# A change to a kernel

A Trainium2 kernel in Tile for eight cores. Each change is traced through the code before it is run; then its result is given, and at the end why.

## The inputs

From the reference program:

~~~python
D_MODEL = 1024
BATCH = 1
SEQ = 2048
DEPTH = 1
CHUNK = 64
Q_BLOCK = 128
EPS = 1e-6
D_MIX = D_MODEL
M_HEADS = 4
M_WIDTH = D_MIX // 2
M_HEAD_DIM = M_WIDTH // M_HEADS
CONV_WIDTH = 4
A_HEADS = 4
A_WIDTH = D_MIX - M_WIDTH
A_HEAD_DIM = A_WIDTH // A_HEADS
A_QK_DIM = A_HEAD_DIM // 2
IN_SIZES = (2 * M_WIDTH, M_WIDTH, M_WIDTH, M_HEADS, M_HEADS, A_WIDTH, A_WIDTH, A_WIDTH)
IN_COLS = sum(IN_SIZES)
IN_SPLITS = tuple(int(s) for s in np.cumsum(IN_SIZES)[:-1])
N_GROUPS = 4
EXPERTS_PER_GROUP = 8
N_EXPERTS = N_GROUPS * EXPERTS_PER_GROUP
TOP_K = 2
D_EXPERT = D_MODEL // 2
MOE_BLOCK = 256
kernel_name = 'hymba_mlstm_diffattn_hmoe_block'
_drawn_inputs = setup_float32
def setup_float32(seed: int = 0) -> dict:
    key = jax.random.key(0)
    ks = jax.random.split(key, 24)
    nrm = jax.random.normal
    f32 = jnp.float32
    L = DEPTH
    gain = lambda k, n: 1.0 + 0.01 * nrm(k, (L, n), f32)
    return {
        'x': nrm(ks[0], (BATCH, SEQ, D_MODEL), f32),
        'norm1_w': gain(ks[1], D_MODEL),
        'w_in': nrm(ks[2], (L, D_MODEL, IN_COLS), f32) * D_MODEL ** -0.5,
        'b_igate': 0.1 * nrm(ks[3], (L, M_HEADS), f32),
        'b_fgate': jnp.linspace(3.0, 6.0, M_HEADS, dtype=f32)[None, :] + 0.1 * nrm(ks[4], (L, M_HEADS), f32),
        'conv_w': nrm(ks[5], (L, CONV_WIDTH, 2 * M_WIDTH), f32) * CONV_WIDTH ** -0.5,
        'conv_b': 0.01 * nrm(ks[6], (L, 2 * M_WIDTH), f32),
        'm_norm_w': gain(ks[7], M_HEAD_DIM),
        'q_norm_w': gain(ks[8], A_QK_DIM),
        'k_norm_w': gain(ks[9], A_QK_DIM),
        'lambda_q1': 0.1 * nrm(ks[10], (L, A_QK_DIM), f32),
        'lambda_k1': 0.1 * nrm(ks[11], (L, A_QK_DIM), f32),
        'lambda_q2': 0.1 * nrm(ks[12], (L, A_QK_DIM), f32),
        'lambda_k2': 0.1 * nrm(ks[13], (L, A_QK_DIM), f32),
        'a_norm_w': gain(ks[14], A_HEAD_DIM),
        'w_out': nrm(ks[15], (L, D_MIX, D_MODEL), f32) * D_MIX ** -0.5,
        'norm2_w': gain(ks[16], D_MODEL),
        'w_group': nrm(ks[17], (L, D_MODEL, N_GROUPS), f32) * D_MODEL ** -0.5,
        'b_group': 0.01 * nrm(ks[18], (L, N_GROUPS), f32),
        'w_expert': nrm(ks[19], (L, D_MODEL, N_EXPERTS), f32) * D_MODEL ** -0.5,
        'b_expert': 0.01 * nrm(ks[20], (L, N_EXPERTS), f32),
        'w_gate': nrm(ks[21], (L, N_EXPERTS, D_MODEL, D_EXPERT), f32) * D_MODEL ** -0.5,
        'w_up': nrm(ks[22], (L, N_EXPERTS, D_MODEL, D_EXPERT), f32) * D_MODEL ** -0.5,
        'w_down': nrm(ks[23], (L, N_EXPERTS, D_EXPERT, D_MODEL), f32) * D_EXPERT ** -0.5,
    }
def setup_float32(seed=0):
    import zlib
    import numpy as np
    out = dict(_drawn_inputs(seed))
    spreads = {}
    factors = {'b_igate': 64.0,
     'conv_b': 4.506,
     'm_norm_w': 3.869,
     'q_norm_w': 5.106,
     'k_norm_w': 4.231,
     'lambda_q1': 5.857,
     'a_norm_w': 4.498,
     'norm2_w': 3.208,
     'b_group': 5.835,
     'b_expert': 4.807}
    for name, (base, spread) in spreads.items():
        noise = np.random.default_rng([zlib.crc32(name.encode()), seed]).standard_normal(out[name].shape)
        drawn = base * np.exp(spread * noise) if base else spread * noise
        out[name] = __import__('jax').numpy.asarray(drawn.astype(out[name].dtype))
    for name, factor in factors.items():
        out[name] = (out[name] * factor).astype(out[name].dtype)
    return out
def setup_inputs():
    return {k: jnp.asarray(v).astype(jnp.bfloat16) for k, v in setup_float32(0).items()}
~~~

## The kernel

This version passes the check below. Parts that the changes do not touch are left out, as marked.

~~~python
import math
from contextlib import ExitStack
import concourse.bass as bass
from concourse import mybir
A = mybir.AluOpType
AF = mybir.ActivationFunctionType
AX = mybir.AxisListType
F32 = mybir.dt.float32
BF = mybir.dt.bfloat16
F16 = mybir.dt.float16
I32 = mybir.dt.int32
U32 = mybir.dt.uint32
GROUPS = [list(range(8))]
# ... lines 14 to 19 stand in the diff
def kernel(tc, ins, outs):
    nc = tc.nc
    V, S, G, T = nc.vector, nc.scalar, nc.gpsimd, nc.tensor
    dma = nc.sync.dma_start
    out = outs[0]
    pid = nc.partition_id()
    head = pid // 2
    def dump(name, ap, shape, dt=F32):
        if DBG:
            d = nc.dram_tensor("dbg_" + name, list(shape), dt, kind="Internal")
            dma(out=d[tuple(slice(None) for _ in shape)], in_=ap)
    xall = [nc.dram_tensor(f"xall{a}", [1024, 1024], BF, kind="Internal") for a in range(2)]
    pc = [nc.dram_tensor(f"pc{a}", [1024, 1024], BF, kind="Internal") for a in range(2)]
    es = ExitStack()
    with es:
        per = es.enter_context(tc.sbuf_pool(name="per", bufs=1))
        ps = es.enter_context(tc.psum_pool(name="ps", bufs=2))
        sm = es.enter_context(tc.sbuf_pool(name="sm", bufs=2))
        def pst(tag, shape, dt=F32):
            return ps.tile(shape, dt, name="ps_" + tag, tag=tag)
        identf = per.tile([128, 128], F32, name="identf")
        G.memset(identf[:], 0.0)
        G.affine_select(out=identf[:], in_=identf[:], compare_op=A.not_equal, fill=1.0, base=0, pattern=[[-1, 128]], channel_multiplier=1)
        identb = per.tile([128, 128], BF, name="identb")
        V.tensor_copy(identb[:], identf[:])
        identh = per.tile([128, 128], F16, name="identh")
        V.tensor_copy(identh[:], identf[:])
# ... lines 47 to 51 left out
        G.affine_select(out=us[:], in_=onesf[:], compare_op=A.is_gt, fill=0.0, base=0, pattern=[[1, 128]], channel_multiplier=-1)
        cmask = per.tile([128, 4, 128], BF, name="cmask")
        G.memset(cmask[:], 0.0)
        G.affine_select(out=cmask[:], in_=cmask[:], compare_op=A.is_ge, fill=NEG, base=0, pattern=[[0, 4], [1, 128]], channel_multiplier=-1)
# ... lines 56 to 62 left out
        G.iota(iota8[:], pattern=[[1, 8]], base=0, channel_multiplier=0, allow_small_or_imprecise_dtypes=True)
        zer16 = per.tile([128, 128], F32, name="zer16")
        V.memset(zer16[:], 0.0)
        pidf = per.tile([128, 1], F32, name="pidf")
        V.tensor_copy(pidf[:], iota8[:, bass.ds(pid, 1)])
        i88 = per.tile([128, 4], F32, name="i88")
        V.tensor_scalar(out=i88[:], in0=iota8[:, 0:4], scalar1=8.0, scalar2=None, op0=A.mult)
        pg4 = per.tile([128, 4], F32, name="pg4")
        V.tensor_scalar(out=pg4[:], in0=i88[:], scalar1=pidf[:], scalar2=None, op0=A.add)
        usm1 = per.tile([128, 128], F16, name="usm1")
        V.tensor_scalar(out=usm1[:], in0=us[:], scalar1=-1.0, scalar2=None, op0=A.add)
        def rsqrt_into(outt, x, scale, eps, n):
            t = sm.tile([128, 16], F32, name="rst", tag="rst")
            V.tensor_scalar(out=t[:, 0:n], in0=x, scalar1=scale, scalar2=eps, op0=A.mult, op1=A.add)
            G.tensor_tensor(out=outt, in0=t[:, 0:n], in1=mhalf[:, 0:n], op=A.pow)
        def run(*gens):
            for g in gens:
                for _ in g:
                    pass
        def step(g, n=1):
            for _ in range(n):
                next(g, None)
        ENG = {mybir.EngineType.PE, mybir.EngineType.DVE, mybir.EngineType.Activation, mybir.EngineType.Pool}
# ... lines 86 to 91 left out
        V.tensor_copy(oh16[:], identf[0:16, 0:16].unsqueeze(2).to_broadcast([16, 16, 128]))
        x = ins["x"][0]
        xts = []
        def load_x(i):
            t = pb2.tile([128, 1024], BF, name="xin", tag="xin", bufs=6)
            dma(out=t[:], in_=x[i * 128:(i + 1) * 128, :])
            xts.append(t)
        load_x(0)
        vr = per.tile([28, 128], BF, name="vr")
        dma(out=vr[0:8, :], in_=ins["norm1_w"][0].rearrange("(k p) -> k p", p=128))
        wv = ins["w_in"][0].rearrange("(k p) n -> p k n", p=128)
        wA = pP.tile([128, 8, 386], BF, name="wA")
        wG = pP.tile([128, 8, 8], BF, name="wG")
        wB = pP.tile([128, 8, 256], BF, name="wB")
        dma(out=wA[:, :, 0:64], in_=wv[:, :, bass.ds(pid * 64 + 2056, 64)])
        dma(out=wA[:, :, 64:128], in_=wv[:, :, bass.ds(pid * 64 + 2568, 64)])
        dma(out=wG[:], in_=wv[:, :, 2048:2056])
        dma(out=wA[:, :, 130:258], in_=wv[:, :, bass.ds(head * 128 + 3080, 128)])
        dma(out=wA[:, :, 258:322], in_=wv[:, :, bass.ds(pid * 64 + 1024, 64)])
        dma(out=wA[:, :, 322:386], in_=wv[:, :, bass.ds(pid * 64 + 1536, 64)])
        for i in range(1, 4):
            load_x(i)
        dma(out=wB[:, :, 0:128], in_=wv[:, :, bass.ds(head * 128, 128)])
        dma(out=wB[:, :, 128:256], in_=wv[:, :, bass.ds(head * 128 + 512, 128)])
        bqk = pP.tile([128, 2, 64], BF, name="bqk")
        dma(out=bqk[:, 0, :], in_=ins["q_norm_w"][0].partition_broadcast(128))
        dma(out=bqk[:, 1, :], in_=ins["k_norm_w"][0].partition_broadcast(128))
        dma(out=vr[16:20, :], in_=ins["conv_w"][0][:, bass.ds(head * 128, 128)])
        dma(out=vr[20:24, :], in_=ins["conv_w"][0][:, bass.ds(head * 128 + 512, 128)])
        dma(out=vr[24:25, :], in_=ins["conv_b"][:, bass.ds(head * 128, 128)])
        dma(out=vr[25:26, :], in_=ins["conv_b"][:, bass.ds(head * 128 + 512, 128)])
        dma(out=vr[8:16, :], in_=ins["norm2_w"][0].rearrange("(k p) -> k p", p=128))
        dma(out=vr[26:27, :], in_=ins["m_norm_w"][:, :])
        dma(out=vr[27:28, :], in_=ins["a_norm_w"][:, :])
        for i in range(4, 16):
            load_x(i)
        bgt = per.tile([128, 2, 4], BF, name="bgt")
        dma(out=bgt[:, 0, :], in_=ins["b_igate"][0].partition_broadcast(128))
        dma(out=bgt[:, 1, :], in_=ins["b_fgate"][0].partition_broadcast(128))
        lamv = pP.tile([128, 4, 64], BF, name="lamv")
        for k, nme in enumerate(["lambda_q1", "lambda_k1", "lambda_q2", "lambda_k2"]):
            dma(out=lamv[:, k, :], in_=ins[nme][0].partition_broadcast(128))
        brb = per.tile([128, 36], BF, name="brb")
        dma(out=brb[:, 0:4], in_=ins["b_group"][0].partition_broadcast(128))
        dma(out=brb[:, 4:36], in_=ins["b_expert"][0].partition_broadcast(128))
        w2b = per.tile([128, 1024], BF, name="w2b")
        dma(out=w2b[:], in_=ins["norm2_w"][0].partition_broadcast(128))
        wrb = per.tile([128, 8, 36], BF, name="wrb")
        dma(out=wrb[:, :, 0:4], in_=ins["w_group"][0].rearrange("(k p) n -> p k n", p=128))
        dma(out=wrb[:, :, 4:36], in_=ins["w_expert"][0].rearrange("(k p) n -> p k n", p=128))
        xo = per.tile([128, 2, 1024], BF, name="xo")
        for a in range(2):
            dma(out=xo[:, a, :], in_=x[bass.ds(pid * 128 + a * 1024, 128), :])
        eg, eu, ed = {}, {}, {}
        def load_expert(pool, g, which="gu", gate=False):
            for nme, key, dct in (("g", "w_gate", eg), ("u", "w_up", eu)):
                if nme in which:
                    t = pool.tile([128, 8, 512], BF, name=f"e{nme}{g}")
                    if gate:
                        G.tensor_copy(t[0:1, 0, 0:1], rcv[1][0:1, 0, 0:1])
                    dma(out=t[:], in_=ins[key][0][bass.ds(pid + 8 * g, 1)].rearrange("e (k p) f -> p (e k) f", p=128))
                    dct[g] = t
        def load_down(pool, g):
            td = pool.tile([128, 4, 1024], BF, name=f"ed{g}")
            dma(out=td[:], in_=ins["w_down"][0][bass.ds(pid + 8 * g, 1)].rearrange("e (k p) f -> p (e k) f", p=128))
            ed[g] = td
        x1 = [per.tile([128, 1024], F32, name=f"x1{a}") for a in range(2)]
        zt = x1[0][:, 0:512].bitcast(BF)
        V.memset(x1[0][:, 0:512], 0.0)
        vc = per.tile([128, 28], F32, name="vc")
        pv = pst("tp", [128, 28], BF)
        T.transpose(pv[:, 0:8], vr[0:8, :], identb[0:8, 0:8])
        V.tensor_copy(vc[:, 0:8], pv[:, 0:8])
        w1s = per.tile([128, 8], F32, name="w1s")
        V.tensor_scalar(out=w1s[:], in0=vc[:, 0:8], scalar1=32.0, scalar2=None, op0=A.mult)
# ... lines 167 to 176 left out
        def small_vectors():
            pv = pst("tp", [128, 28], BF)
            T.transpose(pv[:, 0:28], vr[0:28, :], identb[0:28, 0:28])
# ... lines 180 to 185 left out
            V.tensor_reduce(out=lsum[:], in_=lp[:], axis=AX.X, op=A.add)
            S.activation(out=lexp[:], in_=lsum[:], func=AF.Exp)
            V.scalar_tensor_tensor(out=neglam[:], in0=lexp[:, 1:2], scalar=-(0.8 - 0.6), in1=lexp[:, 0:1], op0=A.add, op1=A.subtract)
            V.tensor_copy(gb[:].unsqueeze(2), bgt[:, :, bass.ds(head, 1)])
            V.tensor_copy(brt[:], brb[:])
            for kt in range(8):
                G.tensor_scalar(out=wr[:, kt, :], in0=wrb[:, kt, :], scalar1=vc[:, 8 + kt:9 + kt], scalar2=None, op0=A.mult)
        oh8 = pP.tile([8, 4, 128], F16, name="oh8")
        oh8s = pP.tile([8, 4], F32, name="oh8s")
        V.tensor_reduce(out=oh8s[:], in_=identf[0:8, 0:8].rearrange("p (j h) -> p j h", h=2), axis=AX.X, op=A.add)
        V.tensor_copy(oh8[:], oh8s[:].unsqueeze(2).to_broadcast([8, 4, 128]))
# ... lines 197 to 199 left out
        mm = pB.tile([128, 16, 2, 65], F16, name="mm")
# ... lines 201 to 207 left out
        def stage_x(g):
            xTg = pb2.tile([128, 8, 512], BF, name="xT", tag="xT")
            xT.append(xTg)
            for j in range(4):
                i = 4 * g + j
                pt = pst("tp", [128, 8, 128], BF)
                for kt in range(8):
                    T.transpose(pt[:, kt, :], xts[i][:, kt * 128:(kt + 1) * 128], identb[:])
                (V.tensor_copy if j % 2 == 0 else S.copy)(xTg[:, :, j * 128:(j + 1) * 128], pt[:])
                junk = pb2.tile([128, 1024], BF, name="junk", tag="junk")
                S.activation(out=junk[:], in_=xts[i][:], func=AF.Square, accum_out=ss[:, i:i + 1])
# ... lines 219 to 221 left out
            G.tensor_tensor(out=rs[:, 4 * g:4 * g + 4], in0=t4[:], in1=mhalf[:, 0:4], op=A.pow)
            rhl = pb2.tile([128, 4, 2], F16, name="rhl", tag="rhl")
            V.tensor_copy(rhl[:, :, 0], rs[:, 4 * g:4 * g + 4])
            V.tensor_tensor(out=rhl[:, :, 1], in0=rs[:, 4 * g:4 * g + 4], in1=rhl[:, :, 0], op=A.subtract)
            rbs[g] = rhl
        def stage_proj(g):
# ... lines 228 to 230 left out
            for j in range(4):
                i = 4 * g + j
                pa = pst("mm", [128, 386])
# ... lines 234 to 240 left out
                S.copy(qk[:, j, :], pa[:, 0:130])
                V.tensor_scalar(out=vx[:, i, 0:128], in0=pa[:, 130:258], scalar1=rs[:, i:i + 1], scalar2=None, op0=A.mult)
                V.tensor_scalar(out=mm[:, i, :, 0:64], in0=pa[:, 258:386].rearrange("p (a f) -> p a f", a=2), scalar1=rs[:, i:i + 1], scalar2=None, op0=A.mult)
            V.tensor_tensor(out=gt[:, 4 * g:4 * g + 4, :], in0=qk[:, :, 128:130], in1=rs[:, 4 * g:4 * g + 4].unsqueeze(2).to_broadcast([128, 4, 2]), op=A.mult)
        def stage_qk(g):
# ... lines 246 to 275 left out
            pt = pst("tp", [128, 2, 512], F16)
# ... lines 277 to 281 left out
            pt = pst("tp", [128, 512], F16)
# ... lines 283 to 313 left out
        def attn_max(g, tag="mm"):
# ... lines 315 to 325 left out
            pt = pst("tp", [128, 512], F16)
# ... lines 327 to 372 left out
        for kt in range(8):
            V.tensor_scalar(out=whi[:, kt, :], in0=wA[:, kt, :], scalar1=w1s[:, kt:kt + 1], scalar2=None, op0=A.mult)
            V.scalar_tensor_tensor(out=wlo[:, kt, :], in0=wA[:, kt, 0:130], scalar=w1s[:, kt:kt + 1], in1=whi[:, kt, 0:130], op0=A.mult, op1=A.subtract)
        for kt in range(8):
# ... lines 377 to 400 left out
        V.scalar_tensor_tensor(out=fab[:], in0=gif[:, 1, :], scalar=-1.0, in1=gif[:, 1, :], op0=A.mult, op1=A.min)
        fe = pB.tile([128, 16], F32, name="fe")
        S.activation(out=fe[:], in_=fab[:], func=AF.Exp)
        fl = pB.tile([128, 16], F32, name="fl")
        S.activation(out=fl[:], in_=fe[:], func=AF.Ln, bias=1.0)
        V.scalar_tensor_tensor(out=gif[:, 1, :], in0=gif[:, 1, :], scalar=0.0, in1=fl[:], op0=A.min, op1=A.subtract)
# ... lines 407 to 413 left out
        V.tensor_tensor_scan(out=bi[:], data0=gr[:, 1, :], data1=zer16[0:16, :], initial=0.0, op0=A.add, op1=A.add)
# ... lines 415 to 418 left out
        V.tensor_scalar(out=R3[:, 2, :], in0=bi[:], scalar1=off[:], scalar2=None, op0=A.add)
        V.tensor_tensor(out=R3[:, 0, :], in0=gr[:, 0, :], in1=R3[:, 2, :], op=A.subtract)
        cm = pB.tile([16, 128], F32, name="cm")
        V.tensor_tensor_scan(out=cm[:], data0=R3[:, 0, :], data1=R3[:, 0, :], initial=0.0, op0=A.max, op1=A.max)
# ... lines 423 to 428 left out
        V.tensor_tensor_scan(out=mrw[:, 1:17], data0=trow[:], data1=trow[:], initial=0.0, op0=A.max, op1=A.max)
# ... lines 430 to 433 left out
        V.tensor_scalar(out=R3[:, 1, :], in0=cm[:], scalar1=mpc[:], scalar2=None, op0=A.max)
        nml = pB.tile([16, 2, 128], F16, name="nml")
        V.tensor_scalar(out=nml[:, 0, :], in0=R3[:, 1, :], scalar1=-1.0, scalar2=None, op0=A.mult)
        V.scalar_tensor_tensor(out=nml[:, 1, :], in0=R3[:, 1, :], scalar=-1.0, in1=nml[:, 0, :], op0=A.mult, op1=A.subtract)
# ... lines 438 to 448 left out
        V.tensor_scalar(out=ab[:], in0=tok[:, 0, :], scalar1=LSC, scalar2=None, op0=A.add)
        ge = pB.tile([128, 4, 16], F32, name="ge")
        V.tensor_tensor(out=ge[:, 0, :], in0=tok[:, 0, :], in1=mbc[:, 1:17], op=A.subtract)
        V.scalar_tensor_tensor(out=ge[:, 1, :], in0=mbc[:, 0:16], scalar=LSC, in1=tok[:, 1, :], op0=A.add, op1=A.subtract)
        V.tensor_tensor(out=ge[:, 2, :], in0=mbc[:, 0:16], in1=mbc[:, 1:17], op=A.subtract)
        V.scalar_tensor_tensor(out=ge[:, 3, :], in0=tok[:, 2, :], scalar=-1.0, in1=tok[:, 1, :], op0=A.mult, op1=A.subtract)
        V.tensor_scalar(out=ge[:, 3, :], in0=ge[:, 3, :], scalar1=85.0, scalar2=None, op0=A.min)
        gx = pB.tile([128, 4, 16], F32, name="gx")
        S.activation(out=gx[:], in_=ge[:], func=AF.Exp)
# ... lines 458 to 469 left out
        for a in range(2):
            for k in range(8):
                dma(out=pc[a][k * 128:(k + 1) * 128, :], in_=zt)
        pM = es.enter_context(tc.sbuf_pool(name="pM", bufs=1))
        pd2 = es.enter_context(tc.sbuf_pool(name="pd2", bufs=2))
        esC = ExitStack()
        pC = esC.enter_context(tc.sbuf_pool(name="pC", bufs=2))
        wo = pC.tile([128, 8, 1024], BF, name="wo", bufs=1)
        dma(out=wo[:], in_=ins["w_out"][0].rearrange("(k p) n -> p k n", p=128))
        attn(0)
        Chs = []
        def mlstm(g):
            pk = pst("tp", [128, 4, 128], F16)
# ... lines 483 to 486 left out
            S.copy(ktok[:], pk[:])
            wvt = pb2.tile([128, 4, 65], F16, name="wvt", tag="wvt")
            V.tensor_tensor(out=wvt[:], in0=mm[:, 4 * g:4 * g + 4, 0, :], in1=gx[:, 0, 4 * g:4 * g + 4].unsqueeze(2).to_broadcast([128, 4, 65]), op=A.mult)
            pu = pst("mm", [128, 4, 65])
            for j in range(4):
                T.matmul(pu[:, j, :], lhsT=ktok[:, j, :], rhs=wvt[:, j, :], start=True, stop=True)
            for j in range(4):
# ... lines 494 to 500 left out
                S.copy(Ch[:], C[:])
                Chs.append((Ch, C))
            pd = pst("s", [128, 4, 128])
            T.matmul(pd[:].rearrange("p a b -> p (a b)"), lhsT=identb[:], rhs=cmask[:].rearrange("p a b -> p (a b)"), start=True, stop=False, skip_group_check=True)
# ... lines 505 to 508 left out
            for j in range(4):
                S.activation(out=D[:, j, :], in_=pd[:, j, :], func=AF.Exp, bias=ab[:, 4 * g + j:4 * g + j + 1])
            pS = pst("s", [128, 4, 128])
# ... lines 512 to 516 left out
            pn = pst("mm", [128, 4, 65])
            for j in range(4):
                T.matmul(pn[:, j, :], lhsT=Pm[:, j, :], rhs=mm[:, 4 * g + j, 0, :], start=True, stop=True)
            nt = pb2.tile([128, 4, 65], F32, name="nt", tag="nt", bufs=1)
            pi = pst("s", [128, 4, 65])
# ... lines 522 to 529 left out
            V.tensor_tensor(out=ni[:, j0:4, :], in0=pi[:, j0:4, :], in1=gx[:, 1, 4 * g + j0:4 * g + 4].unsqueeze(2).to_broadcast([128, n, 65]), op=A.mult)
# ... lines 531 to 538 left out
            S.activation(out=tg_[:], in_=mm[:, 4 * g:4 * g + 4, 1, 0:64], func=AF.Tanh, scale=0.5)
            hh = pb2.tile([128, 4, 64], F32, name="hh", tag="hh", bufs=1)
            V.tensor_tensor(out=hh[:], in0=nt[:, :, 0:64], in1=rc[:].unsqueeze(2).to_broadcast([128, 4, 64]), op=A.mult)
# ... lines 542 to 546 left out
        h2 = [per.tile([128, 1024], BF, name=f"h2{a}") for a in range(2)]
        rt = [per.tile([128, 8], F32, name=f"rt{a}") for a in range(2)]
        rall = per.tile([128, 2, 8, 8], F32, name="rall")
# ... lines 550 to 553 left out
        def exchange_in(a):
            with tc.collective(replica_groups=GROUPS, shared_outs=[rcv[a][:]], sems=1) as cc:
                inc = cc.remote_dma_broadcast_einops(rcv[a][:], snd[a][:], remote_sem=cc.sems[0], rearrange="R p S f -> S p R f")
                cc.wait_inc(cc.sems[0], inc, acquire=[rcv[a][:]])
        cst = {}
        def c1(a):
            rv = rcv[a][:].rearrange("p (h c) f -> p h c f", c=2)
            of = pC.tile([128, 4, 128], F32, name="of", tag="of", bufs=1)
            sqa = pC.tile([128, 2, 512], F32, name="sqa", tag="c4", bufs=1)
            s8 = pC.tile([128, 8], F32, name="s8c", tag="s8")
            S.activation(out=sqa[:, 0].rearrange("p (h c f) -> p h c f", h=4, c=2), in_=rv[:, :, :, 128:192], func=AF.Square)
            V.scalar_tensor_tensor(out=of[:], in0=rv[:, :, 1, 0:128], scalar=neglam[:], in1=rv[:, :, 0, 0:128], op0=A.mult, op1=A.add)
            S.activation(out=sqa[:, 1].rearrange("p (h f) -> p h f", h=4), in_=of[:], func=AF.Square)
            for k in range(2):
                V.tensor_reduce(out=s8[:, 4 * k:4 * k + 4], in_=sqa[:, k].rearrange("p (h f) -> p h f", h=4), axis=AX.X, op=A.add)
            rn = pC.tile([128, 8], F32, name="rnc", tag="rn")
            rsqrt_into(rn[:], s8[:], 1.0 / 128, EPS, 8)
            yield
            hc = pC.tile([128, 1024], F16, name="hc", tag="hc", bufs=1)
            V.tensor_tensor(out=hc[:, 0:512].rearrange("p (h c f) -> p h c f", h=4, c=2), in0=rv[:, :, :, 128:192],
                            in1=rn[:, 0:4].unsqueeze(2).unsqueeze(3).to_broadcast([128, 4, 2, 64]), op=A.mult)
            V.tensor_tensor(out=hc[:, 512:1024].rearrange("p (h f) -> p h f", h=4), in0=of[:],
                            in1=rn[:, 4:8].unsqueeze(2).to_broadcast([128, 4, 128]), op=A.mult)
            cst[a] = hc
        def c23(a):
            hc = cst[a]
            pt = pst("tp", [128, 8, 128], F16)
            for kt in range(8):
                T.transpose(pt[:, kt, :], hc[:, kt * 128:(kt + 1) * 128], identh[:])
            hT = pC.tile([128, 8, 128], F16, name="hT", tag="hT", bufs=1)
            S.activation(out=hT[:, 0:4, :], in_=pt[:, 0:4, :], func=AF.Copy, scale=vc[:, 26:27])
            V.tensor_scalar(out=hT[:, 4:8, :], in0=pt[:, 4:8, :], scalar1=wan[:], scalar2=None, op0=A.mult)
            yield
# ... lines 587 to 589 left out
            def x1t(hf):
                pt = pst("s", [128, 4, 128])
                for k in range(4):
                    kt = hf * 4 + k
                    T.transpose(pt[:, k, :], x1[a][:, kt * 128:(kt + 1) * 128], identf[:])
                S.copy(x1T[:, hf * 4:hf * 4 + 4, :], pt[:])
            for n in range(2):
                px = pst("mm", [128, 512])
# ... lines 598 to 601 left out
                S.activation(out=junk[:, ns], in_=x1[a][:, ns], func=AF.Square, accum_out=s2[:, n:n + 1])
                if n == 0:
                    yield
            x1t(0)
            yield
# ... lines 607 to 616 left out
            yield
            pl = pst("mm", [128, 36])
# ... lines 619 to 631 left out
            S.activation(out=ee[:], in_=gp[:, 0:4], func=AF.Exp, bias=nm[:], accum_out=sg[:])
# ... lines 633 to 635 left out
            V.tensor_scalar(out=ohg[:], in0=i88[:], scalar1=g8[:], scalar2=None, op0=A.is_equal)
            el = pC.tile([128, 4, 8], F32, name="el", tag="el")
            V.tensor_tensor(out=el[:], in0=lg[:].rearrange("p (g e) -> p g e", g=4), in1=ohg[:].unsqueeze(2).to_broadcast([128, 4, 8]), op=A.mult)
            e8 = pC.tile([128, 8], F32, name="e8", tag="e8")
            V.tensor_reduce(out=e8[:], in_=el[:].rearrange("p g e -> p e g"), axis=AX.X, op=A.add)
# ... lines 641 to 643 left out
            V.tensor_tensor(out=dd[:], in0=t8[:, 1:2], in1=t8[:, 0:1], op=A.subtract)
            S.activation(out=dd[:], in_=dd[:], func=AF.Exp)
            j8 = pC.tile([128, 8], U32, name="j8", tag="j8")
            V.max_index(out=j8[:], in_max=t8[:], in_values=e8[:])
            V.tensor_scalar(out=rt[a][:, 0:2], in0=j8[:, 0:2], scalar1=g8[:], scalar2=None, op0=A.add)
            dv = pC.tile([128, 1], F32, name="dv", tag="dv")
            V.scalar_tensor_tensor(out=dv[:], in0=dd[:], scalar=1.0, in1=sg[:], op0=A.add, op1=A.mult)
            V.reciprocal(rt[a][:, 2:3], dv[:])
            V.tensor_tensor(out=rt[a][:, 3:4], in0=rt[a][:, 2:3], in1=dd[:], op=A.mult)
            exchange_rt(a)
            exchange_h2(a, 1)
        def exchange_h2(a, n):
            ns = slice(n * 512, (n + 1) * 512)
            xo_v = xall[a][:, ns].rearrange("(r p) d -> p r d", r=8)
            with tc.collective(replica_groups=GROUPS, shared_outs=[xall[a][:, ns]], sems=1) as cc:
                inc = cc.remote_dma_broadcast_einops(xo_v, h2[a][:, ns], remote_sem=cc.sems[0], repeat="R p d -> S p R d")
                cc.wait_inc(cc.sems[0], inc, acquire=[xall[a][:, ns]])
        def exchange_rt(a):
            with tc.collective(replica_groups=GROUPS, shared_outs=[rall[:, a]], sems=1, stream="rt") as cc:
                inc = cc.remote_dma_broadcast_einops(rall[:, a], rt[a][:], remote_sem=cc.sems[0], repeat="R p e -> S p R e")
                cc.wait_inc(cc.sems[0], inc, acquire=[rall[:, a]])
        iot = pM.tile([128, 4 * CAP], F16, name="iot")
        G.iota(iot[:], pattern=[[301, 4], [1, CAP]], base=1, channel_multiplier=0, allow_small_or_imprecise_dtypes=True)
        goff = pM.tile([128, 4], F32, name="goff")
        G.iota(goff[:], pattern=[[301, 4]], base=1, channel_multiplier=0, allow_small_or_imprecise_dtypes=True)
        rstm = pM.tile([128, 4, 8], F32, name="rstm")
        V.memset(rstm[:], 1.0)
        V.memset(rstm[:, :, 0:1], 0.0)
# ... lines 672 to 687 stand in the diff
        disp = {}
        def dispatch_tiles(a):
            mt = lambda name, shape, dt=F32: pM.tile(shape, dt, name=f"{name}{a}")
            disp[a] = dict(xg=[pd2.tile([128, 1024], BF, name="xg", tag="xg", bufs=4) for _ in range(4)], sidx=mt("sidx", [128, 4], I32),
                           wsl=mt("wsl", [128, 4]), cb=mt("cb", [128, 5]), nxi=mt("nxi", [128, 1], I32), osl=mt("osl", [128, 8]))
        def dispatch(a, tag):
            o = disp[a]
            mt = lambda name, shape, dt=F32: pM.tile(shape, dt, name=name, tag=name, bufs=1)
            ra = rall[:, a]
            va = val[:, a]
            eq = mt("eq", [128, 2, 4, 8])
            V.tensor_tensor(out=eq[:], in0=ra[:, :, 0:2].rearrange("p t k -> p k t").unsqueeze(2).to_broadcast([128, 2, 4, 8]),
                            in1=pg4[:].unsqueeze(1).unsqueeze(3).to_broadcast([128, 2, 4, 8]), op=A.is_equal)
            mk = mt("mk", [128, 4, 8], F16)
            V.tensor_tensor(out=mk[:], in0=eq[:, 0], in1=eq[:, 1], op=A.add)
            incl = mt("incl", [128, 4, 8], F16)
            mkf = mk[:].rearrange("p g t -> p (g t)")
            V.tensor_tensor_scan(out=incl[:].rearrange("p g t -> p (g t)"), data0=rstm[:].rearrange("p g t -> p (g t)"), data1=mkf, initial=0.0, op0=A.mult, op1=A.add)
            pcu = pst(tag, [128, 4, 9])
            T.matmul(pcu[:, :, 0:8], lhsT=onesh[:], rhs=incl[:], start=True, stop=False, skip_group_check=True)
            T.matmul(pcu[:, :, 0:8], lhsT=usm1[:], rhs=mk[:], start=False, stop=True, skip_group_check=True)
            T.matmul(pcu[:, :, 8:9], lhsT=onesh[:], rhs=incl[:, :, 7:8], start=False, stop=True, skip_group_check=True)
            eqw = mt("eqw", [128, 2, 4, 8])
            V.tensor_tensor(out=eqw[:], in0=ra[:, :, 2:4].rearrange("p t k -> p k t").unsqueeze(2).to_broadcast([128, 2, 4, 8]), in1=eq[:], op=A.mult)
            ws = mt("ws", [128, 8])
            V.tensor_reduce(out=ws[:], in_=eqw[:].rearrange("p k g t -> p t (k g)"), axis=AX.X, op=A.add)
            V.tensor_scalar(out=va[:, :, 1], in0=ws[:], scalar1=0.5, scalar2=None, op0=A.mult)
            V.scalar_tensor_tensor(out=va[:, :, 2], in0=ws[:], scalar=0.5, in1=va[:, :, 1], op0=A.mult, op1=A.subtract)
            yield
            key = mt("key", [128, 4, 8])
            V.scalar_tensor_tensor(out=key[:], in0=pcu[:, :, 0:8], scalar=300.0, in1=goff[:].unsqueeze(2).to_broadcast([128, 4, 8]), op0=A.min, op1=A.add)
            V.tensor_tensor(out=key[:], in0=key[:], in1=mk[:], op=A.mult)
            sl = mt("sl", [128, 8])
            V.tensor_reduce(out=sl[:], in_=key[:].rearrange("p g t -> p t g"), axis=AX.X, op=A.add)
            psl = pst(tag, [128, 4, 4])
            for t in range(8):
                oh = pd2.tile([128, 4 * CAP], F16, name="oh", tag="oh", bufs=2)
                V.tensor_scalar(out=oh[:], in0=iot[:], scalar1=sl[:, t:t + 1], scalar2=None, op0=A.is_equal)
                for sb in range(4):
# ... lines 727 to 741 stand in the diff
            V.memset(cb[:, 0:1], 0.0)
            V.tensor_tensor_scan(out=cb[:, 1:5], data0=nbx[:], data1=zer16[:, 0:4], initial=0.0, op0=A.add, op1=A.add)
            nxi = o["nxi"]
            V.tensor_copy(nxi[:], cb[:, 4:5])
# ... lines 746 to 771 stand in the diff
                for kt in range(8):
                    T.matmul(pu_[:, f, :], lhsT=wu[:, kt, f * 128:(f + 1) * 128], rhs=xgT[:, kt, :], start=(kt == 0), stop=(kt == 7))
                yield
# ... lines 775 to 872 stand in the diff
                pf = pst("o", [128, 512])
                for r in range(8):
# ... lines 875 to 882 stand in the diff
                for n in range(2):
                    cc.wait_inc(cc.sems[n], incs[n], acquire=[ev[n][:]])
            for n in range(2):
                dma(out=out[0, a * 1024:(a + 1) * 1024, n * 512:(n + 1) * 512].rearrange("(r p) d -> p r d", r=8), in_=ev[n][:])
        exchange_in(0)
        attn_max(2)
        run(c1(0))
        attn(2, 0, 6)
        run(c23(0))
        attn(2, 6)
        attn_max(3)
        mlstm(2)
# ... lines 895 to 901 stand in the diff
        pD = es.enter_context(tc.sbuf_pool(name="pD", bufs=1, side="right", reuse_waits="tile"))
        with tc.manual_schedule(engines=ENG):
            load_expert(pD, 2, "u", gate=True)
# ... lines 905 to 915 stand in the diff
            step(u[0], 3)
            step(u[1], 3)
            run(k1)
            step(u[1], 3)
            step(k2)
            run(d[0])
            step(k2, 2)
# ... lines 923 to 984 stand in the diff
~~~

## The check

Each version is built for the chip and then run in the instruction-level simulator with its race detector on. The run must end, and the outputs must be finite and agree with the reference within bounds. A version can fail by a data race, a semaphore race, a deadlock, NaN or inf, wrong values, a read of memory that it has not written, or a refusal by the build. The simulator fills memory that was never written with NaN and refuses most reads of bytes that still belong to an earlier tile. Tile gives a tile its slot at its first write; tiles of one tag take their slots in the order in which the code first writes them, while other ready work may be reordered; a deadlock over slots is found when the kernel is built.

## Change 1, to the kernel above

~~~diff
--- before.py
+++ after.py
@@ -14,6 +14,7 @@
 DBG = False
 EPS = 1e-6
 CAP = 128
+XC = 64
 NEG = -30000.0
 def input_shard_spec():
     return {}
@@ -672,16 +673,17 @@
         val = pM.tile([128, 2, 8, 4], F16, name="val")
         G.iota(val[:, :, :, 0], pattern=[[0, 2], [128, 8]], base=0, channel_multiplier=1, allow_small_or_imprecise_dtypes=True)
         G.memset(val[:, :, :, 3:4], 1.0)
-        io7 = pM.tile([128, 4, 7], F32, name="io7")
-        G.iota(io7[:], pattern=[[0, 4], [128, 7]], base=128, channel_multiplier=0, allow_small_or_imprecise_dtypes=True)
-        def slot_index(a, psl, nb, pool, sfx=""):
-            idx = pool.tile([128, nb], I32, name=f"idx{a}_{nb}{sfx}", tag=f"idx{a}_{nb}{sfx}", bufs=1)
+        NXB = (1024 - CAP) // XC
+        iox = pM.tile([128, 4, NXB], F32, name="iox")
+        G.iota(iox[:], pattern=[[0, 4], [XC, NXB]], base=CAP, channel_multiplier=0, allow_small_or_imprecise_dtypes=True)
+        def slot_index(psl, nb, rows=128):
+            idx = pM.tile([rows, nb], I32, name=f"idx{nb}", tag=f"idx{nb}", bufs=1)
             V.tensor_copy(idx[:], psl[:, :, 0])
             return idx
-        def finish_slots(psl, nb, pool, sidx, wsl, sfx=""):
-            sv = pool.tile([128, nb, 4], F32, name=f"sv{nb}{sfx}", tag=f"sv{nb}{sfx}", bufs=1)
+        def finish_slots(psl, nb, sidx, wsl, rows=128):
+            sv = pM.tile([rows, nb, 4], F32, name=f"sv{nb}", tag=f"sv{nb}", bufs=1)
             V.tensor_copy(sv[:], psl[:])
-            sif = pool.tile([128, nb], F32, name=f"sif{nb}{sfx}", tag=f"sif{nb}{sfx}", bufs=1)
+            sif = pM.tile([rows, nb], F32, name=f"sif{nb}", tag=f"sif{nb}", bufs=1)
             V.tensor_scalar(out=sif[:], in0=sv[:, :, 3], scalar1=-4096.0, scalar2=4096.0, op0=A.mult, op1=A.add)
             V.tensor_tensor(out=sidx[:], in0=sif[:], in1=sv[:, :, 0], op=A.add)
             V.tensor_tensor(out=wsl[:], in0=sv[:, :, 1], in1=sv[:, :, 2], op=A.add)
@@ -727,15 +729,15 @@
                     T.matmul(psl[:, sb, :], lhsT=oh[:, sb * 128:(sb + 1) * 128], rhs=va[:, t, :], start=(t == 0 and sb == 0), stop=(t == 7), skip_group_check=True)
                 if t == 3:
                     yield
-            idx = slot_index(a, psl, 4, pM)
+            idx = slot_index(psl, 4)
             for g in range(4):
                 G.indirect_dma_start(out=o["xg"][g][:], out_offset=None, in_=xall[a][:, :], in_offset=bass.IndirectOffsetOnAxis(ap=idx[:, g:g + 1], axis=0))
             yield
-            finish_slots(psl, 4, pM, o["sidx"], o["wsl"])
+            finish_slots(psl, 4, o["sidx"], o["wsl"])
             pos = mt("pos", [128, 4, 9])
             V.tensor_copy(pos[:], pcu[:])
-            ex = mt("ex", [128, 4, 7])
-            V.tensor_tensor(out=ex[:], in0=pos[:, :, 8:9].to_broadcast([128, 4, 7]), in1=io7[:], op=A.is_gt)
+            ex = mt("ex", [128, 4, NXB])
+            V.tensor_tensor(out=ex[:], in0=pos[:, :, 8:9].to_broadcast([128, 4, NXB]), in1=iox[:], op=A.is_gt)
             nbx = mt("nbx", [128, 4])
             V.tensor_reduce(out=nbx[:], in_=ex[:], axis=AX.X, op=A.add)
             cb = o["cb"]
@@ -746,26 +748,26 @@
             ox = mt("ox", [128, 4, 8])
             V.scalar_tensor_tensor(out=ox[:], in0=pos[:, :, 0:8], scalar=float(CAP), in1=mk[:], op0=A.is_ge, op1=A.mult)
             cbs = mt("cbs", [128, 4])
-            V.tensor_scalar(out=cbs[:], in0=cb[:, 0:4], scalar1=128.0, scalar2=-127.0, op0=A.mult, op1=A.add)
+            V.tensor_scalar(out=cbs[:], in0=cb[:, 0:4], scalar1=float(XC), scalar2=1.0 - CAP, op0=A.mult, op1=A.add)
             ov = mt("ov", [128, 4, 8])
             V.tensor_tensor(out=ov[:], in0=pos[:, :, 0:8], in1=cbs[:].unsqueeze(2).to_broadcast([128, 4, 8]), op=A.add)
             V.tensor_tensor(out=ov[:], in0=ov[:], in1=ox[:], op=A.mult)
             osl = o["osl"]
             V.tensor_reduce(out=osl[:], in_=ov[:].rearrange("p g t -> p t g"), axis=AX.X, op=A.add)
         hids = {}
-        def turn(xg, tag="xgT", bufs=2):
-            xgT = pd2.tile([128, 8, CAP], BF, name=tag, tag=tag, bufs=bufs)
-            pt = pst("tp", [128, 8, 128], BF)
+        hids = {}
+        def turn(xg, n=CAP):
+            xgT = pd2.tile([128, 8, n], BF, name=f"xgT{n}", tag=f"xgT{n}", bufs=2 if n == CAP else 1)
+            pt = pst("tp", [128, 8, n], BF)
             for kt in range(8):
-                T.transpose(pt[:, kt, :], xg[:, kt * 128:(kt + 1) * 128], identb[:])
+                T.transpose(pt[:, kt, :], xg[0:n, kt * 128:(kt + 1) * 128], identb[0:n, 0:n])
             V.tensor_copy(xgT[:], pt[:])
             return xgT
-        def up(key, xgT, g):
-            wg, wu = eg[g], eu[g]
+        def up(key, xgT, wg, wu, n=CAP):
             hid = pd2.tile([128, 4, CAP], BF, name="hid", tag="hid")
             hids[key] = hid
-            pg_ = pst("mm", [128, 4, CAP])
-            pu_ = pst("s", [128, 4, CAP])
+            pg_ = pst("mm", [128, 4, n])
+            pu_ = pst("s", [128, 4, n])
             for f in range(4):
                 for kt in range(8):
                     T.matmul(pg_[:, f, :], lhsT=wg[:, kt, f * 128:(f + 1) * 128], rhs=xgT[:, kt, :], start=(kt == 0), stop=(kt == 7))
@@ -775,98 +777,86 @@
                 if f % 2 == 1:
                     fs = slice(f - 1, f + 1)
                     sl_ = pd2.tile([128, 2, CAP], F32, name="sl_", tag="sl_")
-                    S.activation(out=sl_[:], in_=pg_[:, fs, :], func=AF.Tanh, scale=0.5)
-                    V.scalar_tensor_tensor(out=sl_[:], in0=sl_[:], scalar=1.0, in1=pg_[:, fs, :], op0=A.add, op1=A.mult)
-                    V.tensor_tensor(out=hid[:, fs, :], in0=pu_[:, fs, :], in1=sl_[:], op=A.mult)
+                    S.activation(out=sl_[:, :, 0:n], in_=pg_[:, fs, :], func=AF.Tanh, scale=0.5)
+                    V.scalar_tensor_tensor(out=sl_[:, :, 0:n], in0=sl_[:, :, 0:n], scalar=1.0, in1=pg_[:, fs, :], op0=A.add, op1=A.mult)
+                    V.tensor_tensor(out=hid[:, fs, 0:n], in0=pu_[:, fs, :], in1=sl_[:, :, 0:n], op=A.mult)
                     yield
-        def down(key, a, wd, sidx, wsl):
+        def down(key, a, wd, sidx, wsl, n=CAP):
             hid = hids[key]
             y = pd2.tile([128, 1024], BF, name="yo", tag="yo")
-            for n in range(2):
-                py = pst("o", [128, 512])
+            for h in range(2):
+                py = pst("o", [n, 512])
                 for f in range(4):
-                    T.matmul(py[:], lhsT=hid[:, f, :], rhs=wd[:, f, n * 512:(n + 1) * 512], start=(f == 0), stop=(f == 3))
-                if n == 0:
-                    S.activation(out=y[:, 0:512], in_=py[:], func=AF.Copy, scale=wsl)
+                    T.matmul(py[:], lhsT=hid[:, f, 0:n], rhs=wd[:, f, h * 512:(h + 1) * 512], start=(f == 0), stop=(f == 3))
+                if h == 0:
+                    S.activation(out=y[0:n, 0:512], in_=py[:], func=AF.Copy, scale=wsl)
                     yield
                 else:
-                    V.tensor_scalar(out=y[:, 512:1024], in0=py[:], scalar1=wsl, scalar2=None, op0=A.mult)
-            G.indirect_dma_start(out=pc[a][:, :], out_offset=bass.IndirectOffsetOnAxis(ap=sidx, axis=0), in_=y[:], in_offset=None, bounds_check=1023, oob_is_err=False)
+                    V.tensor_scalar(out=y[0:n, 512:1024], in0=py[:], scalar1=wsl, scalar2=None, op0=A.mult)
+            G.indirect_dma_start(out=pc[a][:, :], out_offset=bass.IndirectOffsetOnAxis(ap=sidx, axis=0), in_=y[0:n, :], in_offset=None, bounds_check=1023, oob_is_err=False)
             yield
-        def ffn_block(a, xg, g, sidx, wsl):
-            run(up("x", turn(xg, "xgTx", 1), g), down("x", a, ed[g], sidx, wsl))
+        def ffn_up(a, g, xgT):
+            return up((a, g), xgT, eg[g], eu[g])
         def ffn_down(a, g):
             o = disp[a]
             yield from down((a, g), a, ed[g], o["sidx"][:, g:g + 1], o["wsl"][:, g:g + 1])
-        def overflow_slots(a, sls, sfx=""):
-            psl = pst("mm", [128, 1, 4])
+        xs, xw = {}, {}
+        def extra_prep(a, tag, ctr=None):
+            o = disp[a]
+            mt = lambda name, shape, dt=F32: pM.tile(shape, dt, name=name, tag=name, bufs=1)
+            osl, cbx = o["osl"], mt("cbx", [128, 4])
+            if ctr is None:
+                V.tensor_scalar(out=cbx[:], in0=o["cb"][:, 1:5], scalar1=0.0, scalar2=None, op0=A.is_le)
+            else:
+                osl = mt("sls", [128, 8])
+                V.tensor_scalar(out=osl[:], in0=o["osl"][:], scalar1=ctr[:], scalar2=None, op0=A.subtract)
+                V.tensor_scalar(out=cbx[:], in0=o["cb"][:, 1:5], scalar1=float(XC), scalar2=ctr[:], op0=A.mult, op1=A.is_le)
+            oh = pd2.tile([128, 8, XC], F16, name="oh", tag="oh", bufs=2)
+            V.tensor_tensor(out=oh[:], in0=iot[:, 0:XC].unsqueeze(1).to_broadcast([128, 8, XC]), in1=osl[:].unsqueeze(2).to_broadcast([128, 8, XC]), op=A.is_equal)
+            gf = mt("gf", [128, 1])
+            V.tensor_reduce(out=gf[:], in_=cbx[:], axis=AX.X, op=A.add)
+            V.tensor_scalar(out=gf[:], in0=gf[:], scalar1=3.0, scalar2=8.0, op0=A.min, op1=A.mult)
+            ei = mt(f"ei{a}", [128, 1], I32)
+            V.tensor_tensor(out=ei[:], in0=gf[:], in1=pidf[:], op=A.add)
+            yield
+            psl = pst(tag, [XC, 1, 4])
             for t in range(8):
-                oh = pd2.tile([128, 4 * CAP], F16, name="oh", tag="oh", bufs=2)
-                V.tensor_scalar(out=oh[:, 0:128], in0=iot[:, 0:128], scalar1=sls[:, t:t + 1], scalar2=None, op0=A.is_equal)
-                T.matmul(psl[:, 0, :], lhsT=oh[:, 0:128], rhs=val[:, a, t, :], start=(t == 0), stop=(t == 7))
-            idx = slot_index(a, psl, 1, pM, sfx)
-            xg = pd2.tile([128, 1024], BF, name="xg5" + sfx, tag="yo" if sfx else "xg5", bufs=2 if sfx else 1)
+                T.matmul(psl[:, 0, :], lhsT=oh[:, t, :], rhs=val[:, a, t, :], start=(t == 0), stop=(t == 7))
+            idx = slot_index(psl, 1, XC)
+            xg = pd2.tile([XC, 1024], BF, name="xg5", tag="xg5", bufs=1) if ctr is None else pd2.tile([XC, 1024], BF, name="xgl", tag="yo")
             G.indirect_dma_start(out=xg[:], out_offset=None, in_=xall[a][:, :], in_offset=bass.IndirectOffsetOnAxis(ap=idx[:, 0:1], axis=0))
-            sidx = pM.tile([128, 1], I32, name=f"osidx{a}{sfx}", tag=f"osidx{a}{sfx}", bufs=1)
-            wsl = pM.tile([128, 1], F32, name=f"owsl{a}{sfx}", tag=f"owsl{a}{sfx}", bufs=1)
-            finish_slots(psl, 1, pM, sidx, wsl, sfx)
-            return (sidx, wsl), xg
-        def block_group(a, ctr):
-            gq = pM.tile([128, 4], F32, name="gq", tag="gq", bufs=1)
-            if ctr is None:
-                V.tensor_scalar(out=gq[:], in0=disp[a]["cb"][:, 1:5], scalar1=0.0, scalar2=None, op0=A.is_le)
-            else:
-                V.tensor_scalar(out=gq[:], in0=disp[a]["cb"][:, 1:5], scalar1=128.0, scalar2=ctr, op0=A.mult, op1=A.is_le)
-            gf = pM.tile([128, 1], F32, name="gf", tag="gf", bufs=1)
-            V.tensor_reduce(out=gf[:], in_=gq[:], axis=AX.X, op=A.add)
-            return gf
-        def overflow_prep(a):
-            cb = disp[a]["cb"]
-            slots, xg = overflow_slots(a, disp[a]["osl"])
-            gf = block_group(a, None)
-            gs = pM.tile([128, 2], F32, name="gs", tag="gs", bufs=1)
-            V.tensor_scalar(out=gs[:, 0:1], in0=cb[:, 4:5], scalar1=1.0, scalar2=None, op0=A.is_equal)
-            V.tensor_scalar(out=gs[:, 1:2], in0=cb[:, 4:5], scalar1=1.0, scalar2=5.0, op0=A.is_gt, op1=A.mult)
-            V.scalar_tensor_tensor(out=gs[:, 0:1], in0=gf[:], scalar=1.0, in1=gs[:, 0:1], op0=A.add, op1=A.mult)
-            si = pM.tile([128, 1], I32, name=f"si{a}")
-            V.tensor_tensor(out=si[:], in0=gs[:, 0:1], in1=gs[:, 1:2], op=A.add)
-            return slots, xg, si
+            sidx, wsl = mt(f"xsidx{a}", [XC, 1], I32), mt(f"xwsl{a}", [XC, 1])
+            finish_slots(psl, 1, sidx, wsl, XC)
+            xs[a] = (xg, sidx, wsl, ei)
+        def extra_expert(a):
+            return nc.values_load(xs[a][3][0:1, 0:1], engines=[mybir.EngineType.SP], min_val=0, max_val=31)
+        def load_extra(e, which, gate=None):
+            for nme in which:
+                t, key = xw[nme], {"g": "w_gate", "u": "w_up", "d": "w_down"}[nme]
+                if gate is not None:
+                    G.tensor_copy(t[0:1, 0, 0:1], gate)
+                dma(out=t[:], in_=ins[key][0][bass.ds(e, 1)].rearrange("e (k p) f -> p (e k) f", p=128))
+        def extra_up(a):
+            return up(("x", a), turn(xs[a][0], XC), xw["g"], xw["u"], XC)
+        def extra_down(a):
+            yield from down(("x", a), a, xw["d"], xs[a][1][:, 0:1], xs[a][2][:, 0:1], XC)
         def more_blocks(a):
             o = disp[a]
-            n = nc.values_load(o["nxi"][0:1, 0:1], min_val=0, max_val=8)
-            ctr = pM.tile([128, 1], F32, name=f"ctr{a}")
-            V.memset(ctr[:], 0.0)
-            with tc.For_i(0, n, 1):
-                sls = pM.tile([128, 8], F32, name="sls", tag="sls", bufs=1)
-                V.tensor_scalar(out=sls[:], in0=o["osl"][:], scalar1=ctr[:], scalar2=None, op0=A.subtract)
-                gf = block_group(a, ctr[:])
-                gi = pM.tile([128, 1], I32, name="gi", tag="gi", bufs=1)
-                V.tensor_copy(gi[:], gf[:])
-                (sidx2, wsl2), xg2 = overflow_slots(a, sls, "L")
-                gv = nc.values_load(gi[0:1, 0:1], min_val=0, max_val=3)
-                for g in tc.Switch(gv, 4):
-                    ffn_block(a, xg2, g, sidx2[:, 0:1], wsl2[:, 0:1])
-                V.tensor_scalar(out=ctr[:], in0=ctr[:], scalar1=128.0, scalar2=None, op0=A.add)
-        def select(prep):
-            return nc.values_load(prep[2][0:1, 0:1], min_val=0, max_val=5)
-        def switch(a, prep, sel, work):
-            (sidx, wsl), xg5, _ = prep
-            for arm in tc.Switch(sel, 6, hint=f"ov{a}"):
-                with tc.manual_schedule(engines=ENG):
-                    if 1 <= arm <= 4:
-                        work(lambda: up("x", turn(xg5, "xgTx", 1), arm - 1), down("x", a, ed[arm - 1], sidx[:, 0:1], wsl[:, 0:1]))
-                    else:
-                        work(None, None)
-                if arm == 5:
-                    more_blocks(a)
-        def ret_in(a):
-            rp = [pR.tile([128, 8, 512], BF, name=f"rp{a}{n}", tag=f"rp{n}") for n in range(2)]
+            n = nc.values_load(o["nxi"][0:1, 0:1], min_val=0, max_val=16)
+            with tc.If(n > 1, preferred_fallthrough_block=False):
+                ctr = pM.tile([128, 1], F32, name=f"ctr{a}")
+                V.memset(ctr[:], float(XC))
+                with tc.For_i(1, n, 1):
+                    run(extra_prep(a, "mm", ctr))
+                    load_extra(extra_expert(a), "gud")
+                    run(extra_up(a), extra_down(a))
+                    V.tensor_scalar(out=ctr[:], in0=ctr[:], scalar1=float(XC), scalar2=None, op0=A.add)
+        def ret_in(a, rp):
             src = pc[a][:, :].rearrange("(s p) d -> p s d", s=8)
             with tc.collective(replica_groups=GROUPS, shared_outs=[rp[0][:], rp[1][:]], sems=2) as cc:
                 incs = [cc.remote_dma_broadcast_einops(rp[n][:], src[:, :, n * 512:(n + 1) * 512], remote_sem=cc.sems[n], rearrange="R p S d -> S p R d") for n in range(2)]
                 for n in range(2):
                     cc.wait_inc(cc.sems[n], incs[n], acquire=[rp[n][:]])
-            return rp
         def ret_sum(a, rp):
             fo = [pR.tile([128, 512], BF, name=f"fo{a}{n}", tag=f"fo{n}") for n in range(2)]
             for n in range(2):
@@ -875,8 +865,7 @@
                     T.matmul(pf[:], lhsT=identb[:], rhs=rp[n][:, r, :], start=(r == 0), stop=(r == 7))
                 V.tensor_tensor(out=fo[n][:], in0=pf[:], in1=x1[a][:, n * 512:(n + 1) * 512], op=A.add)
             return fo
-        def ret_out(a, rp):
-            ev = [pR.tile([128, 8, 512], BF, name=f"ev{a}{n}", tag=f"ev{n}") for n in range(2)]
+        def ret_out(a, rp, ev):
             fo = ret_sum(a, rp)
             with tc.collective(replica_groups=GROUPS, shared_outs=[ev[0][:], ev[1][:]], sems=2, stream="ret") as cc:
                 incs = [cc.remote_dma_broadcast_einops(ev[n][:], fo[n][:], remote_sem=cc.sems[n], repeat="R p d -> S p R d") for n in range(2)]
@@ -895,7 +884,7 @@
         mlstm(3)
         dispatch_tiles(0)
         run(dispatch(0, "mm"))
-        prep0 = overflow_prep(0)
+        run(extra_prep(0, "mm"))
         attn(3)
         exchange_in(1)
         esB.close()
@@ -905,11 +894,12 @@
             load_down(pD, 2)
             load_expert(pD, 3)
             load_down(pD, 3)
+            xw.update({n: pD.tile([128, 8, 512], BF, name="x" + n) for n in "gu"})
             xg = disp[0]["xg"]
             xt0 = turn(xg[0])
             xt1 = turn(xg[1])
-            u = [up((0, 0), xt0, 0), up((0, 1), xt1, 1)]
-            d = [ffn_down(0, g) for g in range(2)]
+            u = [ffn_up(0, 0, xt0), ffn_up(0, 1, xt1)]
+            d = [ffn_down(0, g) for g in range(4)]
             k1, k2 = c1(1), c23(1)
             step(u[0], 3)
             step(k1)
@@ -923,62 +913,63 @@
             xt2 = turn(xg[2])
             step(k2)
             step(d[1])
-            sel0 = select(prep0)
-            tc.switch_hint({e: sel0 for e in ENG}, 6, label="ov0")
             run(k2)
+            xe = extra_expert(0)
+            load_extra(xe, "g", rall[0:1, 1, 0, 0:1])
             run(d[1])
             xt3 = turn(xg[3])
-        dispatch_tiles(1)
-        def work0(xup, xdown):
-            u2, u3 = up((0, 2), xt2, 2), up((0, 3), xt3, 3)
-            d2 = ffn_down(0, 2)
+            dispatch_tiles(1)
+            u2, u3 = ffn_up(0, 2, xt2), ffn_up(0, 3, xt3)
             dp = dispatch(1, "tp")
-            step(u2, 3)
-            step(dp)
-            step(u2, 2)
+            step(u2, 5)
             step(dp)
             step(u2)
+            step(d[2])
+            step(dp)
             step(u3)
             step(dp)
             step(u3, 2)
-            run(d2)
+            run(d[2])
             step(u3, 3)
+            run(d[3])
             run(dp)
-            if xup:
-                run(xup())
-            run(ffn_down(0, 3))
-            if xup:
-                run(xdown)
-        switch(0, prep0, sel0, work0)
         esC.close()
         pR = es.enter_context(tc.sbuf_pool(name="pR", bufs=1, reuse_waits="tile"))
-        rp = ret_in(0)
+        rp = [pR.tile([128, 8, 512], BF, name=f"rp{n}") for n in range(2)]
+        xw["d"] = pR.tile([128, 4, 1024], BF, name="xd")
         with tc.manual_schedule(engines=ENG):
             xg = disp[1]["xg"]
+            load_extra(xe, "ud", xg[3][0:1, 0:1])
             xt0 = turn(xg[0])
             xt1 = turn(xg[1])
-            u = [up((1, 0), xt0, 0), up((1, 1), xt1, 1)]
-            run(u[0])
-            prep1 = overflow_prep(1)
-            run(u[1])
-            sel1 = select(prep1)
-            ret_out(0, rp)
+            run(ffn_up(1, 0, xt0))
+            run(ffn_up(1, 1, xt1))
+            ux = extra_up(0)
+            run(ffn_down(1, 0))
+            step(ux, 3)
+            p1 = extra_prep(1, "tp")
+            step(p1)
+            step(ux, 3)
+            run(ffn_down(1, 1))
+            run(extra_down(0))
+            run(p1)
+        more_blocks(0)
+        ret_in(0, rp)
+        xe = extra_expert(1)
+        load_extra(xe, "gud")
+        with tc.manual_schedule(engines=ENG):
             xt2 = turn(xg[2])
-            run(ffn_down(1, 0))
-            u2 = up((1, 2), xt2, 2)
-            step(u2, 3)
             xt3 = turn(xg[3])
-            tc.switch_hint({e: sel1 for e in ENG}, 6, label="ov1")
-            step(u2, 3)
-            run(ffn_down(1, 1))
+            run(ffn_up(1, 2, xt2))
+            u3 = ffn_up(1, 3, xt3)
+            step(u3, 3)
             run(ffn_down(1, 2))
-        def work1(xup, xdown):
-            run(up((1, 3), xt3, 3))
-            if xup:
-                run(xup())
+            step(u3, 3)
+            ret_out(0, rp, (eg[0], eu[0]))
+            ux = extra_up(1)
             run(ffn_down(1, 3))
-            if xup:
-                run(xdown)
-        switch(1, prep1, sel1, work1)
-        rp = ret_in(1)
-        ret_out(1, rp)
+            run(ux)
+            run(extra_down(1))
+        more_blocks(1)
+        ret_in(1, rp)
+        ret_out(1, rp, (eg[1], eu[1]))
~~~

### Trace

1. Hunks in order.
   - `XC = 64` is added.
   - `io7` becomes `iox` [128,4,14]. `slot_index` and `finish_slots` take `rows` and always use pM.
   - Dispatch: `ex`, `nbx` and `cbs` count 64-row blocks.
   - `turn`, `up` and `down` take `n`. Tags become `xgT128` (2 slots) and `xgT64` (1).
   - Switch arms are replaced by `extra_prep`, `extra_expert`, `load_extra`, `extra_up` and `extra_down`, which always run. `more_blocks` handles the second block onward under `tc.If`.
   - `ret_in` and `ret_out` receive `rp` and `ev`; `ev` is now (`eg[a]`, `eu[a]`).
   - Schedule: `xw` g and u in pD, d in pR; new order of generators.

2. Block arithmetic. `NXB` = 896/64 = 14, and `iox` holds 128, 192, ..., 960. A count of 128 gives no block, 129 one, 192 one, 193 two, 1024 fourteen. `cbs` = 64·cb − 127, so position 128 in a group with cb=0 gives `ov` = 1, and 191 gives 64. `iot[:, 0:XC]` is 1..64, so block 0 matches. In the loop `ctr` starts at 64, so slot 65 becomes 1. The bound `max_val=16`: a token picks both experts in one group and the core owns one expert per group, so its counts sum to at most 1024. One group gives 14 blocks and two of 512 give 12. The bound holds.

3. Expert choice. Block 0 counts `cb[:,1:5] <= 0`: with cumulative ends 0,1,1,2 the count is 1, so group 1, which is correct. Block 1 counts ends·64 <= 64: 0, 64, 64 qualify, giving 3, also correct. With no overflow the count is 4, `min` 3, times 8, plus pid: at most 31, within `max_val=31`. `pidf` and `gf` are fp32 small integers, exact on conversion to I32.

4. Empty block, the likely data case. `osl` is 0, `oh` is zero everywhere, so `psl` is zero on 64 partitions. `idx` is 0 and row 0 of `xall` is gathered. `sif` = 4096, so `sidx` = 4096, beyond `bounds_check=1023`, with `oob_is_err=False`. `wsl` is 0 and multiplies finite values. Nothing lands in `pc`, and no NaN arises.

5. Shapes at n=64. `lhsT=oh[:, t, :]` is [128,64], rhs [128,4], so output is 64 partitions, matching `pst(tag, [XC, 1, 4])`. The transpose takes `xg[0:64, ...]` with `identb[0:64, 0:64]` into [128,64]. `pg_` [128,4,64] fp32 is 1 KiB, inside one bank. In `down`, `hid[:, f, 0:64]` yields py [64,512]; `wsl` and `sidx` are [64,1]. `y[0:64, :]` is fully written before the scatter. `hid` and `sl_` are written and read only at 0:64. The four f groups each start with `start=(kt == 0)`. The Trainium skill's PSUM page says this clears bits for the bank, not data; group f is finished before f+1 starts, so no partial sum is lost.

6. Operand legality. The `oh` compare is one VectorE `tensor_tensor` on SBUF inputs starting at partition 0 with zero steps; fp16 against fp32 computes in fp32 and 1..64 is exact. `scalar1=float(XC), scalar2=ctr[:]` mixes an immediate with a [P,1] pointer. GpSimd gate copies read SBUF only, both operands [1,1].

7. First writes of the new weights. `xw["g"]` is written by the gate `G.tensor_copy` from `rall[0:1, 1, 0, 0:1]`, then by the DMA. Can the gate hang GpSimd? `run(k2)` stands before it and holds `exchange_rt(1)`, on every core, so each sender reaches its send before its own gate. `xw["u"]` and `xw["d"]` are gated on `xg[3]` of dispatch 1, which the third `step(dp)` gathers earlier. `extra_up(0)` and `extra_down(0)` come after all three loads. `xe` is loaded on SP only, and `dma` is `nc.sync.dma_start`, the same engine; it is rebound only after both uses.

8. Slots, first phase. `up` has six yields. u[0] and u[1] receive six steps each before `xt2`, so `xgT128` slots are free. The `hid` tiles for (0,0) and (0,1) are drained by `run(d[0])` and `run(d[1])` before u2 and u3 begin. `step(d[2])` follows the sixth u2 step, so its `hid` is complete. Dispatch with tag "tp" holds both tp slots (`pcu`, `psl`). Does a `turn` fall between? `xt3` is turned before `dp` starts, and the next turn is after `run(dp)`. No cycle.

9. Slots, second phase. `extra_up(0)` performs its turn when called, then `hid` for ("x",0) takes the slot freed by `run(ffn_down(1, 0))`. `p1` takes tp only after its yield, with no later turn waiting inside it. `xg5` has one slot: the gather of `p1` overwrites block 0's rows, but the turn reading them stands earlier. `xsidx0`/`xsidx1`, `xwsl0`/`xwsl1` and `ei0`/`ei1` have separate tags, so `extra_down(0)`, though started after `step(p1)`, keeps its indices.

10. `more_blocks(0)`. Each trip remakes `xs[0]`; its gather goes to tag "yo", not `xg5`, so block 0 of half 1 in `xg5` survives until `extra_up(1)`. The loop reloads all of `xw`; afterwards `load_extra(xe, "gud")` reloads it for half 1 and Tile tracks that order. "yo" has two slots: `xgl` and then `y`, with `xgl` already turned. The skipped branch leaves `xs[0]` as a Python name for loop tiles, but no later line uses `xs[0]`.

11. Scatter then return. `ret_in(0, rp)` now follows `extra_down(0)` and `more_blocks(0)`, so all `pc[0]` writes precede its read; `ret_in(1, rp)` likewise.

12. `ev` as `eg[0]`, `eu[0]`: peers write into weight tiles. Last reads are in `ffn_up(1, 0)`, run before. `eg[1]`, `eu[1]` are last read in `ffn_up(1, 1)`. The extra block uses `xw`, not `eg`, so nothing reads those tiles again as weights. `shared_outs` names them, so the collective is told which bytes must be ready on each core; shape [128,8,512] BF equals the old `ev`. Could `rp` be overwritten by `ret_in(1, rp)` while `ret_sum(0)` reads it? The tile is named in `shared_outs`, and the read precedes it in code.

13. Last phase. u(1,2) and u(1,3) take the two `hid` slots; `ffn_down(1, 2)` frees one, and ("x",1) is first written after `ffn_down(1, 3)`. `ret_sum` uses "o" between completed downs. PE waits for `rp`, whose senders stand before that point on every core.

14. Space. pD grows by 16 KiB, to 56 KiB as printed, while `pd2` shrinks by 1 KiB; pR falls from 34 to 26 KiB. pD takes over after `esB.close()`. In pb2, `xin` 12, `xT` 16 and `junk` 4 KiB make 32 KiB; if pb2, pP and pB are closed there, `wA`, `wB` and `mm` add about 14 KiB, with `whi`, `wlo` and more unprinted. The pools' opening lines are left out, so the total cannot be formed; it is the open risk.

15. Weighing. No fault is met in the printed lines. The riskiest new access is the remote write into `eg[0]`/`eu[0]`, closed by `shared_outs=[ev[0][:], ev[1][:]]` after `run(ffn_up(1, 0, xt0))`. The residual risks are space in pD and the conditional loop's build. The forecast is a pass.

Verdict before the run: it passes the check (chance of passing: 73 in 100).

### Result

The version passed the check.

## Why change 1 passed

A near version deadlocked:

~~~text
concourse.bass_interp.DeadlockException: Deadlock detected!
Tile xg5_3580 (needed by I-3543, BassTileConditionalBlock from kernel.py::846) is waiting for a slot of tag 'xg5' (without tag= or offset=, a tile's tag is its name) of pool 'pd2' (bufs=1); all of that tag's slots are held by xg5_3516.
If the tiles on a line above must be live at the same time, raise bufs= for their tag or give some of them another tag.
Core 0, ins I-3710, InstRemoteDMABroadcastHostgenTriggerAnt from kernel.py::857 deadlocked waiting for instruction I-3706, InstDMACopy from kernel.py::796 to complete in instruction I-3710
[cut]
~~~

From that version to this one:

~~~diff
--- before.py
+++ after.py
@@ -824,5 +824,5 @@
                 T.matmul(psl[:, 0, :], lhsT=oh[:, t, :], rhs=val[:, a, t, :], start=(t == 0), stop=(t == 7))
             idx = slot_index(psl, 1, XC)
-            xg = pd2.tile([XC, 1024], BF, name="xg5", tag="xg5", bufs=1)
+            xg = pd2.tile([XC, 1024], BF, name="xg5", tag="xg5", bufs=1) if ctr is None else pd2.tile([XC, 1024], BF, name="xgl", tag="yo")
             G.indirect_dma_start(out=xg[:], out_offset=None, in_=xall[a][:, :], in_offset=bass.IndirectOffsetOnAxis(ap=idx[:, 0:1], axis=0))
             sidx, wsl = mt(f"xsidx{a}", [XC, 1], I32), mt(f"xwsl{a}", [XC, 1])
~~~

The easiest place to break was the gather target inside the loop of `more_blocks`. `extra_prep(1, "tp")` writes block 0 of half 1 into `xg5`, a tag with one slot, and `run(p1)` stands before `more_blocks(0)`. That tile is still needed: `extra_up(1)` calls `turn(xs[a][0], XC)` with `a` equal to 1, only after the conditional.

The line that keeps it right is `pd2.tile([XC, 1024], BF, name="xgl", tag="yo")` for `ctr` not None. The loop's tile then takes a slot of `yo`, whose tiles `y` are released once their scatter has read them. Within a trip, `xgl` takes one `yo` slot and the later `y` the other.

The near version made the loop's tile with `tag="xg5", bufs=1` too. Its message names the pair: `xg5_3580`, needed by a `BassTileConditionalBlock`, waits for the slot held by `xg5_3516`. The holder is, likely, half 1's tile from `p1`: its reader stands after the conditional, while the conditional is one unit that cannot start without the slot. That `xg5` has one slot (`bufs=1`) and that `xg5_3516` holds it comes from the message; that a slot is held until all accesses to its tile are done is Tile's release rule. The cut message also lists a remote broadcast waiting on a DMA copy, likely held up behind that block.

On a chip. No chip run of this version is shown, and a pass in the simulator leaves that open.

The trace in hindsight. The forecast was right. Step 10 decided it: "its gather goes to tag "yo", not `xg5`" is the line the near version lacked; it presents this as bytes surviving, where the near version met a slot deadlock.

Step 3's "0, 64, 64 qualify, giving 3" holds: ends 0,1,1,2 times 64 are 0, 64, 64, 128, tested against `ctr` = 64; three qualify, so the sum is right and group 3 follows. Thus step 3 stands after recount. 

Step 14 rests on left-out pool lines; the pass settles its space doubt, and that the conditional loop builds. Step 10 also names "yo" as two slots, which `pd2` with `bufs=2` confirms.

To carry over. When a helper that allocates a single-slot tag is also called inside a conditional or loop, check whether a tile of that tag made before the block is still read after it; if so, and if that read cannot be reordered ahead of the block, give the block's tile another tag or slot.
